# A change to a kernel

A Trainium2 kernel in Tile. Each change is traced through the code before it is run; then its result is given, and at the end why.

## The inputs

From the reference program:

~~~python
D_MODEL = 1024
BATCH = 1
SEQ = 256
DEPTH = 2
CHUNK = 64
Q_BLOCK = 128
NORM_EPS = 1e-6
NEG_INF = -1e30
N_EVEN = (DEPTH + 1) // 2
N_ODD = DEPTH // 2
RWKV_HEAD_DIM = 64
RWKV_WIDTH = D_MODEL // 2
RWKV_HEADS = RWKV_WIDTH // RWKV_HEAD_DIM
DECAY_LORA = 64
ICLR_LORA = 64
GATE_LORA = 160
RWKV_GN_EPS = 1e-5 * RWKV_HEAD_DIM
RWKV_SPLITS = (RWKV_WIDTH, 2 * RWKV_WIDTH, 3 * RWKV_WIDTH,
               3 * RWKV_WIDTH + DECAY_LORA, 3 * RWKV_WIDTH + DECAY_LORA + ICLR_LORA)
RWKV_COLS = 3 * RWKV_WIDTH + DECAY_LORA + ICLR_LORA + GATE_LORA
S5_WIDTH = D_MODEL - RWKV_WIDTH
S5_GROUP = 16
S5_GROUPS = S5_WIDTH // S5_GROUP
S5_STATE = 64
S5_DT_MIN = 1e-3
S5_DT_MAX = 1e-1
IN_COLS = RWKV_COLS + S5_WIDTH
MIX_WIDTH = RWKV_WIDTH + S5_WIDTH
DIFF_HEAD_DIM = 64
DIFF_V_DIM = 2 * DIFF_HEAD_DIM
DIFF_HEADS = D_MODEL // DIFF_V_DIM
DIFF_WIDTH = DIFF_HEADS * DIFF_V_DIM
MEM_LEN = 256
MEM_HEADS = 4
MEM_HEAD_DIM = D_MODEL // MEM_HEADS
D_FF = 2816
N_EXPERTS = 8
TOP_K = 2
def setup_inputs(seed=0):
    out = dict(first_inputs(seed))
    for name, value in second_inputs(seed + 1).items():
        if name != "x":
            out[name + "_2"] = value
    return out
def setup_inputs(seed=0):
    import zlib
    import numpy as np
    out = dict(_drawn_inputs(seed))
    spreads = {}
    factors = {'norm_xattn': 4.277,
     'norm_mem': 3.4,
     'xa_q_gain': 3.645,
     'xa_k_gain': 3.684,
     'rw_k_k': 7.463,
     's5_lam_re': 200.0,
     's5_b_glu': 2.719,
     'da_lam_q1': 25.817,
     'q_norm_2': 3.664,
     'conv_b_2': 5.832,
     'da_q_gain': 4.366,
     'da_k_gain': 4.727,
     'da_lam_k2': 4.632,
     'da_sub_gain': 4.121,
     'moe_b_router': 16.68}
    for name, (base, spread) in spreads.items():
        noise = np.random.default_rng([zlib.crc32(name.encode()), seed]).standard_normal(out[name].shape)
        drawn = base * np.exp(spread * noise) if base else spread * noise
        out[name] = jnp.asarray(drawn.astype(out[name].dtype))
    for name, factor in factors.items():
        out[name] = (out[name] * factor).astype(out[name].dtype)
    return out
~~~

## The kernel

This version passes the check below. Parts that the changes do not touch are left out, as marked.

~~~python
import math
from contextlib import ExitStack
from itertools import chain
import numpy as np
import concourse.bass as bass
import concourse.tile as tile
from concourse import mybir
from concourse._compat import with_exitstack
F32 = mybir.dt.float32
F32R = mybir.dt.float32r
AF = mybir.ActivationFunctionType
ALU = mybir.AluOpType
AX = mybir.AxisListType
PSUM = bass.MemoryType.PSUM
D = 1024
S = 256
KT = 8
D_FF = 2816
D_FF_EXPERT = 3584
# ... lines 20 to 28 left out
def mix(main, *others):
    todo, i, res = [(g, p) for g, p in others], 0, None
    def step(g):
        nonlocal res
        try:
            next(g[0])
        except StopIteration as e:
            todo.remove(g)
            res = e.value if g[0] is others[-1][0] else res
    for _ in main:
        for g in list(todo):
            if i in g[1]:
                step(g)
        i += 1
    while todo:
        for g in list(todo):
            step(g)
    return res
class Beside:
    def __init__(self):
        self.gens = []
    def add(self, gen):
# ... lines 51 to 63 left out
        self.tiles, self.per = tiles, tiles[0].shape[1]
    def __getitem__(self, ix):
        return self.tiles[ix[1] // self.per][(ix[0], ix[1] % self.per) + ix[2:]]
class Model:
    def __init__(self, ctx, tc, t):
# ... lines 69 to 73 left out
        self.gp = P("gain", 1)
        self.dram = P("dram", 2, space=bass.MemoryType.DRAM)
        self.ident = self.const.tile([128, 128], F32, name="ident")
# ... lines 77 to 86 left out
        self.tg, self.alias, self.np = "", {}, None
        self.floor, self.count, self.low = None, 0, 0
        self.pre = self.next_gain = self.hold = None
    def phase(self, name, nb=2, nacc=4, nps=0, nx=1):
        st = ExitStack()
        self.alias = {}
        Q = lambda n, b: st.enter_context(self.tc.tile_pool(name=name + n, bufs=b, space=PSUM, reuse_waits="tile"))
        self.ps, self.acc = Q("_ps", nps or 8 - nacc), Q("_acc", nacc)
        P = lambda n, b: st.enter_context(self.tc.tile_pool(name=name + n, bufs=b, reuse_waits="tile"))
        self.xtp, self.work, self.nb = P("_xt", nx), P("_work", 2), nb
        return st
    def weights(self, name, nw, nraw):
        st = ExitStack()
        P = lambda n, b: st.enter_context(self.tc.tile_pool(name=name + n, bufs=b, reuse_waits="tile"))
# ... lines 101 to 103 left out
    def more_raw(self, name, n):
        st = ExitStack()
        ring = self.ring
        self.own, self.more = ring, [st.enter_context(self.tc.tile_pool(name=name + "_raw", bufs=n, reuse_waits="tile"))] * n
# ... lines 108 to 110 left out
    def cc(self, name):
        c0, c1 = CC[name]
        return self.call[:, c0 - 128:c1 - 128]
    def pps(self, name, n):
        return self.ppt[:, self.pcol[name]:self.pcol[name] + n]
    def pp(self, name, i):
        return self.ppt[:, self.pcol[name] + i:self.pcol[name] + i + 1]
    def weight(self, src, a, b, then=None):
        nc, n = self.nc, a * b
        assert n <= 2048
        st = lambda i: ExitStack()
        if not self.tg:
            self.count += 1
            if self.count == 1 and self.hold:
                hold, self.hold = self.hold, None
                st = lambda i: self.tc.issue_after(hold[i].ins)
            if 1 < self.count <= 4 and self.floor:
                st = lambda i: self.tc.issue_after(self.floor[i].ins)
# ... lines 129 to 144 left out
    def fetch(self, src, a, b, pool=None):
# ... lines 146 to 154 left out
    def mm(self, out, lhsT, rhs, start, stop):
        self.nc.tensor.matmul(out, lhsT, rhs, start=start, stop=stop)
# ... lines 157 to 160 left out
    def bank(self):
        return self.ps.tile([128, 512], F32, name="ps")
    def accs(self, n=4):
        return [self.acc.tile([128, 512], F32, name="acc") for _ in range(n)]
    def split(self, h, l, src, scale=None):
        nc = self.nc
        if scale is None:
            return nc.scalar.copy(h, src), nc.vector.tensor_sub(l, src, h.bitcast(F32))
        return nc.scalar.activation(h, src, AF.Copy, scale=scale), nc.vector.scalar_tensor_tensor(l, src, scale, h.bitcast(F32), ALU.mult, ALU.subtract)
    def ntile(self, sh, name, bufs=2, dt=F32, pool=None):
        if pool is None and self.np is not None and not self.tg:
            return self.np.tile(sh, dt, name=name, bufs=NBUFS.get(name, 2))
        return (pool or self.work).tile(sh, dt, name=self.alias.get(name, self.tg + name), bufs=bufs)
# ... lines 174 to 180 left out
    def bcast(self, src, n, queue=None):
        g = self.gp.tile([128, 1024], F32, name="gain") if not self.tg and "gain" not in self.alias else self.ntile([128, 1024], "gain", self.nb)
# ... lines 183 to 185 left out
        self.nc.scalar.activation(out, src, AF.Square, accum_out=accum)
# ... lines 187 to 204 left out
    def norm_t(self, h, gain, parts=None, pre=None, tg=None):
# ... lines 206 to 242 left out
    def next_norm(self, block, h, order, hold=False):
# ... lines 244 to 251 left out
        both = dict(zip("ab", map(steps, range(2))))
# ... lines 253 to 256 left out
    def rows_out(self, accs, w, parts, first, last):
        todo = []
        for k0, k1, at in parts:
# ... lines 260 to 262 left out
        order = [(i, b, n) for i in range(m + 1) for b in range(2) for n in range(2)]
        for i, b, n in sorted(order, key=lambda e: e[1:]) if last else order:
            at, wt, k = todo[i]
# ... lines 266 to 293 left out
    def shifted(self, p, f, i, dst, n=128):
        nc = self.nc
        src = p[:n, f * 256:(f + 1) * 256]
        nc.scalar.activation(dst, src, AF.Copy, scale=self.omu[:n, i:i + 1])
        nc.vector.scalar_tensor_tensor(dst[:, 1:], src[:, :-1], self.pp("rw_mu", i)[:n], dst[:, 1:], ALU.mult, ALU.add)
    def hybrid_in(self, h, pool):
# ... lines 300 to 302 left out
        T = lambda name, sh: pool.tile(sh, F32, name=name)
        self.omu = T("omu", [128, 15])
        nc.vector.tensor_scalar(self.omu, self.ppt[:, self.pcol["rw_mu"]:self.pcol["rw_mu"] + 15], -1.0, 1.0, ALU.mult, ALU.add)
# ... lines 306 to 308 left out
        raw, *wt = (self.work.tile([128, KT, 32], dt, name="rw_" + n, bufs=1) for n, dt in (("ka", F32), ("LD", F32R), ("LO", F32R)))
        nc.sync.dma_start(raw, w[:, 1792:1824].rearrange("(k p) n -> p k n", p=128))
        self.split(*wt, raw)
# ... lines 312 to 314 left out
        for dst, base in ((k, 4), (r, 0), (v, 8)):
            for j in range(2):
                p = self.lin_t(w, (base + 2 * j) * 128, x)
                for f in range(2):
                    self.shifted(p, f, base + 2 * j + f, dst[:, 2 * j + f, :])
                if dst is v:
                    yield
            if dst is r:
                p = self.bank()
                for kk in range(KT):
                    self.mm3(p[:32, :S], tuple(y[:, kk, :] for y in wt), tuple(y[:, kk, :] for y in x), kk == 0, kk == KT - 1)
                self.shifted(p, 0, 14, gd2, 32)
# ... lines 327 to 333 stand in the diff
        wdad, gd1, gd2, zk, zr, zv, _ = z
        pool = self.work
        T = lambda name, sh, bufs=1: pool.tile(sh, F32, name="rw_" + name, bufs=bufs)
        lora, gup1, gup2 = T("lora", [128, 512]), T("g1", [128, 512]), T("g2", [32, 512])
        with self.tc.issue_after(self.floor[0].ins):
            nc.scalar.dma_start(lora[:64], t["rw_w_up"][0])
            nc.scalar.dma_start(lora[64:], t["rw_a_up"][0])
            nc.scalar.dma_start(gup1, t["rw_g_up"][0][:128])
# ... lines 342 to 346 left out
        nc.vector.tensor_scalar(oka, self.pps("rw_k_a", 4), -1.0, 1.0, ALU.mult, ALU.add)
        bc = lambda name: self.pps(name, 4)[:, :, None].to_broadcast([128, 4, 128])
        sel = self.cc("sel8").rearrange("p (i h) -> p i h", i=4)
        lw = math.exp(-0.5)
# ... lines 351 to 361 left out
        for hf in range(2):
# ... lines 363 to 397 left out
                nc.vector.tensor_tensor_scan(sig[:, i], self.cc("reset"), sig[:, i], 0.0, ALU.mult, ALU.add)
# ... lines 399 to 405 left out
            AR = T("AR", [128, 4, 2, 128])
# ... lines 407 to 417 left out
            LD, LO = T("LD", [128, 8, 64]), T("LO", [128, 8, 64])
            XK, MB = T("XK", [128, 8, 128]), T("MB", [128, 8, 128])
            mk = lambda n, c0, c1: self.cc(n)[:, None, c0:c1].to_broadcast([128, 4, c1 - c0])
            for src, isb in ((be, True), (ka, False)):
                for x in range(2):
                    yield
                    hs = slice(x * 64, x * 64 + 64)
                    p = self.accs(1)[0]
                    for i in range(4):
                        for c in range(2):
                            self.mm(p[c * 64:(c + 1) * 64, i * 128:(i + 1) * 128], src[hs, i, c * 64:(c + 1) * 64],
                                    AR[hs, i, :, c * 64:(c + 1) * 64], True, True)
                    p3 = p.rearrange("p (i t) -> p i t", i=4)
                    js = slice(x, 8, 2)
                    if isb:
                        nc.vector.tensor_mul(LD[:, js, :], p3[:, :, :64], mk("diag", 0, 64))
                        nc.vector.tensor_mul(LO[:, js, :], p3[:, :, :64], mk("off", 0, 64))
                        nc.vector.tensor_mul(MB[:, js, :64], p3[:, :, 64:], mk("tri", 64, 128))
                    else:
                        nc.vector.tensor_mul(XK[:, js, :], p3, mk("tri", 0, 128))
            yield
            d1 = self.dram.tile([8, 8, 16, 16], F32, name="rw_d1")
            d2 = self.dram.tile([2, 64, 16, 16], F32, name="rw_d2")
            Lp = T("Lp", [128, 8, 16])
            nc.vector.reduce_sum(Lp, LD.rearrange("p j (b t) -> p j t b", b=4), axis=AX.X)
            bounce.dma_start(d1.rearrange("j g s t -> (g s) j t"), Lp)
# ... lines 444 to 453 stand in the diff
                    yield
                q = tmp[:, :n * w].rearrange("p (t s) -> p t s", t=n)
                nc.vector.tensor_mul(q, Lc[:, s, s + 1:, None].to_broadcast([64, n, w]), Dm[:, s, None, :w].to_broadcast([64, n, w]))
# ... lines 457 to 463 stand in the diff
                bounce.dma_start(Dc[:, e], d2[e].rearrange("(j g) t s -> (g t) j s", j=8))
                for c in ((slice(0, 128),), (slice(0, 64), slice(64, 128)))[e]:
                    n = c.stop - c.start
                    dst = De0[c] if e == 0 else De1[c, :, c]
                    nc.vector.tensor_mul(dst.rearrange("p j (b s) -> p j b s", b=4),
                                         Dc[c, e, :, None, :].to_broadcast([n, 8, 4, 16]), bm[c].to_broadcast([n, 8, 4, 16]))
            yield
            RW = T("RW", [128, 8, 128])
            Kt, V = T("Kt", [128, 8, 64]), T("V", [128, 8, 64])
            for src, dst in ((lambda i: v[:, i, :], V), (lambda i: AR[:, i, 0, :], RW[:, :, :64]),
                             (lambda i: be[:, i, :], MB[:, :, 64:]), (lambda i: ka[:, i, :], Kt)):
                yield
                p = self.accs(1)[0]
                for i in range(4):
                    nc.tensor.transpose(p[:, i * 128:(i + 1) * 128], src(i), self.ident)
                nc.scalar.copy(dst, p.rearrange("p (j d) -> p j d", j=8))
# ... lines 480 to 484 left out
            self.mm(p, self.cc("heads"), a.rearrange("p i t -> p (i t)"), True, True)
# ... lines 486 to 514 left out
            G = RW
            for it in range(3):
                yield
                ps = both(MT, G)
                if it == 0:
                    G = T("G", [128, 8, 128])
# ... lines 521 to 523 left out
            ps = both(De1, G)
# ... lines 525 to 530 left out
            H = T("LD", [128, 2, 4, 64])
# ... lines 532 to 581 left out
            hb = lambda y: y[:, :, None].to_broadcast([128, 8, 64])
# ... lines 583 to 587 left out
            nc.scalar.activation(sq, o, AF.Square)
# ... lines 589 to 593 left out
            p = self.accs(1)[0]
            for i in range(4):
                nc.tensor.transpose(p[:, i * 128:(i + 1) * 128], o2[:, i * 128:(i + 1) * 128], self.ident)
            y = ka
            for i in range(4):
                nc.scalar.activation(y[:, i, :], p[:, i * 128:(i + 1) * 128], AF.Identity, bias=self.pp("rw_ln_b", i), scale=self.pp("rw_ln_w", i))
            nc.vector.tensor_add(y, y, a)
            nc.vector.tensor_mul(y, y, g)
# ... lines 602 to 621 stand in the diff
        V.tensor_mul(f, li, dt)
        V.tensor_scalar_mul(f, f, 1.0 / (2 * math.pi))
        R = 1.5 * 2.0 ** 23
        V.tensor_scalar(dt, f, R, -R, ALU.add, ALU.add)
# ... lines 626 to 744 stand in the diff
        ygh, ygl = (pool.tile([128, 4, S], F32R, name="z" + e) for e in "kr")
        self.split(ygh, ygl, yg)
        for c in range(2):
            wt = self.wcols(t["s5_w_glu"][0], c * 256, c * 256 + 256)
            p = self.bank()
            for f in range(2):
# ... lines 751 to 769 stand in the diff
                self.tc.tile_pool(name="s5ps", bufs=1, space=PSUM, reuse_waits="tile") as ps2:
# ... lines 771 to 777 stand in the diff
            brief = ExitStack()
            ssm = self.s5(z[-1], pool, brief.enter_context(self.tc.tile_pool(name="s5b", bufs=1, reuse_waits="tile")), ps2, yg)
            with self.tc.issue_after(self.floor[0].ins):
                nc.scalar.dma_start(self.call, t["c_all"][:, 128:])
# ... lines 782 to 792 stand in the diff
            parts += [(k, k + 2, [e[:, k:k + 2] for e in y]) for k in (0, 2)]
            accs = [self.bank(), self.bank()] + [ps2.tile([128, 512], F32, name="s5_p" + e) for e in ("", "y")]
            for i, e in enumerate((parts[:1], parts[1:2], parts[2:])):
                self.rows_out(accs, t["hy_w_out"][0], e, i == 0, i == 2)
            return self.residual(h, accs, True), kv
    def transpose4(self, src, dst, pt=None):
        nc = self.nc
        pt = self.bank() if pt is None else pt
        for j in range(2):
            for b in range(2):
                nc.tensor.transpose(pt[:, j * 256 + b * 128:j * 256 + (b + 1) * 128], src[:, b, j * 128:(j + 1) * 128], self.ident)
        nc.scalar.copy(dst, pt.rearrange("p (j t) -> p j t", j=2))
    def row_gain(self, src, n):
        g = self.work.tile([128, 256], F32, name=self.tg + "rgain")
        self.nc.scalar.dma_start(g[:, :n], src[None, :].to_broadcast([128, n]))
        return g
    def head_norm(self, p, gain):
        nc = self.nc
        ss = self.work.tile([128, 2], F32, name=self.tg + "hn_ss")
        xn = self.work.tile([128, 2, 256], F32, name=self.tg + "hn_x", bufs=self.nb)
# ... lines 813 to 818 left out
    def aside(self):
        st = ExitStack()
# ... lines 821 to 823 left out
    def within_aside(self, gen):
        while True:
            with self.aside():
                try:
                    next(gen)
                except StopIteration as e:
                    return e.value
            yield
# ... lines 832 to 840 left out
    def mem_kv(self, l, pre=None, tg=None):
        nc, t = self.nc, self.t
        x = self.norm_t(None, None, pre=pre or self.mem_norm(l), tg=tg)
        kg = self.row_gain(t["xa_k_gain"][l], 256)
        kv = self.dram.tile([128, 2, KT, 256], F32, name="kv")
        w = t["xa_w_kv"][l]
        m_kT = lambda: self.work.tile([128, 2, 256], F32, name=self.tg + "m_kT", bufs=self.nb)
        def put_k(hd, kn):
            o = m_kT()
            self.transpose4(kn, o)
            nc.scalar.dma_start(kv[:, 0, 2 * hd:2 * hd + 2, :], o)
        last = None
        for hd in range(4):
            kn = self.head_norm(self.lin(w, hd * 256, (hd + 1) * 256, x), kg)
            if last is not None:
                put_k(hd - 1, last)
            last = kn
            yield
        for hd in range(4):
            p = self.lin(w, D + hd * 256, D + (hd + 1) * 256, x)
            if hd == 0:
                put_k(3, last)
            o = m_kT()
            nc.scalar.copy(o, p.rearrange("p (b n) -> p b n", b=2))
            nc.scalar.dma_start(kv[:, 1, 2 * hd:2 * hd + 2, :], o)
            yield
        return kv
    def mem_attn(self, l, h, kv):
# ... lines 869 to 872 left out
        scale = 256 ** -0.5
# ... lines 874 to 876 left out
        W = lambda name, sh, bufs=2: self.work.tile(sh, F32, name="m_" + name, bufs=bufs)
        for hd in range(4):
# ... lines 879 to 881 left out
            sc = self.accs(1)[0].rearrange("p (b m) -> p b m", b=2)
# ... lines 883 to 904 left out
    def diff_attn(self, h):
        nc, t, V = self.nc, self.t, self.nc.vector
        W = lambda name, sh, dt=F32, bufs=2: self.work.tile(sh, dt, name="d_" + name, bufs=bufs)
        init = 0.8 - 0.6 * math.exp(-0.3)
        scale = 64 ** -0.5
# ... lines 910 to 921 left out
        sg = W("sg", [128, 1], bufs=1)
# ... lines 923 to 942 left out
        def attend(g, qT, kn, v):
# ... lines 944 to 946 left out
            sc = W("sc", [128, 2, 2, 384])
# ... lines 948 to 1001 left out
        for g in range(4):
# ... lines 1003 to 1010 left out
            if g == 1:
                with self.aside():
                    mn = self.mem_norm(1)
# ... lines 1014 to 1016 left out
        while True:
# ... lines 1018 to 1020 left out
            except StopIteration as e:
                kv = e.value
# ... lines 1023 to 1037 left out
    def swiglu(self, h):
# ... lines 1039 to 1042 left out
        def up(f):
            pg = self.lin_t(t["ff_w_gate"][0], f * 256, x)
            pu = self.lin_t(t["ff_w_up"][0], f * 256, x)
            sg = self.work.tile([128, 512], F32, name="sg")
# ... lines 1047 to 1066 left out
    def moe(self, h):
        nc, t, V = self.nc, self.t, self.nc.vector
        W = lambda name, sh, dt=F32, bufs=2: self.work.tile(sh, dt, name="e_" + name, bufs=bufs)
        E, FT = 8, D_FF_EXPERT // 512
# ... lines 1071 to 1082 left out
        cc = lambda n: mc[:, MC[n][0] - 256:MC[n][1] - 256]
# ... lines 1084 to 1096 left out
        T = lambda name: W(name, [128, 2, E], bufs=1)
        lg, o1, o2, gt, pos, rank = (T(n) for n in ("lg", "o1", "o2", "gt", "pos", "rank"))
        one = W("sel", [128, 2, E], F32R, bufs=1)
        sel = one.bitcast(F32)
        above, same = (W(n, [128, 2, E, E], bufs=1) for n in ("above", "same"))
        mi = W("mi", [128, 1], mybir.dt.int32, bufs=1)
        v2 = lambda name: W(name, [128, 2], bufs=1)
        m1, m2, g2 = v2("m1"), v2("m2"), v2("g2")
        all8 = lambda y: y[:, :, None].to_broadcast([128, 2, E])
        flat = lambda y: y.rearrange("p b e -> p (b e)")
# ... lines 1107 to 1125 left out
            V.tensor_mul(same, same, cc("before").rearrange("p (e f) -> p e f", e=E)[:, None].to_broadcast([128, 2, E, E]))
# ... lines 1127 to 1203 left out
        def experts(groups, s0):
# ... lines 1205 to 1246 left out
            with self.tc.manual_schedule(engines={nc.tensor.engine, nc.scalar.engine, nc.vector.engine}):
# ... lines 1248 to 1254 left out
                for q, (n, f) in enumerate(tiles):
# ... lines 1256 to 1268 left out
                    split = lambda: self.split(*at, pt.rearrange("p (j s) -> p j s", j=4))
# ... lines 1270 to 1304 left out
        cols = lambda w, c0, c1: (w[:, c0:c1].rearrange("(k p) n -> p k n", p=128), KT, c1 - c0)
# ... lines 1306 to 1313 left out
    def attn3(self, l, h):
        nc, t, V = self.nc, self.t, self.nc.vector
        W = lambda name, sh, dt=F32, bufs=2: self.work.tile(sh, dt, name="b_" + name, bufs=bufs)
# ... lines 1317 to 1320 left out
        cc = lambda n: hc[:, HC[n][0]:HC[n][1]]
        pp = W("pp", [128, 4], bufs=1)
# ... lines 1323 to 1338 left out
        src = self.rel[:, :, :]
# ... lines 1340 to 1342 left out
        def attend(kt, q, k, v, scale, bias, aug=None):
            sc = W("sc", [128, 2, 384])
# ... lines 1345 to 1382 left out
        two = lambda p: p.rearrange("p (b n) -> p b n", b=2)
# ... lines 1384 to 1407 left out
        nc.scalar.activation(f2, f2, AF.Exp, scale=-1.0)
        nc.scalar.activation(f2, f2, AF.Ln, bias=1.0)
        V.scalar_tensor_tensor(fg, fg, 0.0, f2, ALU.min, ALU.subtract)
        V.tensor_tensor_scan(fg, hc[:76, HC["one"][0]:HC["one"][1]].to_broadcast([76, S]), fg, 0.0, ALU.mult, ALU.add)
        fh, fq, fk = W("fh", [76, S], F32R, bufs=1), W("fq", [76, S], F32R, bufs=1), W("fk", [76, 3, S], F32R, bufs=1)
        fc = cc("fcol")[:76]
        nc.scalar.activation(fh, fg, AF.Copy, scale=8.0)
        fh = fh.bitcast(F32)
# ... lines 1416 to 1421 left out
        def latent():
# ... lines 1423 to 1459 left out
            co, si = cc("cos")[rs], cc("sin")[rs]
# ... lines 1461 to 1476 left out
        def heads(qk, v, kt0, bias, aug=None):
# ... lines 1478 to 1538 left out
    def conv_ffn(self, l, h):
# ... lines 1540 to 1547 left out
        def up(f):
            u = [self.work.tile([128, 2, S], F32, name=n) for n in ("cg", "cv")]
            for e in range(2):
                p = self.lin_t(t["w_up_2"][l], e * D_FF + f * 256, x).rearrange("p (f t) -> p f t", f=2)
                for j in range(2):
                    blk = e * nb // 2 + 2 * f + j
                    dst = u[e][:, j]
# ... lines 1555 to 1571 left out
def tile_model(ctx, tc, t, out, first="mix0", last="conv1"):
# ... lines 1573 to 1578 left out
    kv = None
    todo = PHASES[PHASES.index(first):PHASES.index(last) + 1]
    wst, extra, more = None, ExitStack(), 0
    gains = {"mem": "norm_xattn", "ff": "norm_ffn", "mix": "norm_mix", "hyb": "ln_mix_pre_2", "conv": "ln_ffn_pre_2"}
    for ph, nxt in zip(todo, todo[1:] + [None]):
# ... lines 1584 to 1599 left out
        if ph == "mix0":
            h, kv = m.hybrid_mix(h)
            continue
        with m.phase(ph, **SIZES.get(ph, {})):
            if ph.startswith("mem"):
                l = int(ph[-1])
                if kv is None:
                    kv = run(m.mem_kv(l))
                h = m.mem_attn(l, h, kv)
                if nxt == "moe":
                    m.moe_early(EARLY)
                kv = None
            if ph == "mix1":
                h, kv = m.diff_attn(h)
# ... lines 1614 to 1621 left out
    extra.close()
    for b in range(2):
        for n in range(2):
            c = slice(n * 512, (n + 1) * 512)
            (nc.sync, nc.scalar)[n].dma_start(out[0][b * 128:(b + 1) * 128, c], h[:, b, c])
def layouts(a):
    def cols(v):
        v = np.asarray(v, np.float32).ravel()
# ... lines 1630 to 1639 stand in the diff
    rows = lambda v: np.repeat(v.reshape(4, 8, 64).transpose(1, 0, 2).reshape(8, 256), 16, 0)
    out["s5_par"] = np.ascontiguousarray(np.concatenate([e for v in per for e in (cols(v), rows(v))], 1))
    w, bf = np.asarray(a["w_in_2"]), np.asarray(a["b_f_2"])
    misc, pp = np.zeros((2, D, 128), np.float32), np.zeros((2, 128, 4), np.float32)
    for c in range(0, 12, 3):
        for j in range(2):
            misc[:, :, 64 * j + c:64 * j + c + 3] = w[:, :, 2720 + j::2]
            pp[:, 64 * j + c:64 * j + c + 3, 0] = bf[:, j::2]
    misc[:, :, 96:] = w[:, :, 1536:1568]
    pp[:, :, 1:3] = np.asarray(a["q_norm_2"]).reshape(2, 2, 128).transpose(0, 2, 1)
    pp[:, :, 3] = np.asarray(a["kv_norm_2"])
    out["hyb_misc"], out["hyb_pp"] = misc, pp
    out["conv_pp"] = np.stack([np.concatenate([cols(v) for v in (*w, b)], 1)
                               for w, b in zip(np.asarray(a["conv_w_2"]), np.asarray(a["conv_b_2"]))])
    return out
PP = [("rw_mu", 15), ("rw_w0", 4), ("rw_a0", 4), ("rw_k_k", 4), ("rw_k_a", 4), ("rw_r_k", 4), ("rw_ln_w", 4), ("rw_ln_b", 4),
      ("s5_d", 4), ("s5_b_glu", 4),
      ("da_q_gain", 1), ("da_k_gain", 1), ("da_sub_gain", 1)]
def const_tiles():
    p = np.arange(128)[:, None]
    q = np.arange(64)[None, :]
    s = p % 64
    c = {}
    c["ident"] = np.eye(128)
    c["tri"] = np.concatenate([s < q, s <= q], 1)
    c["diag"] = (s < q) & (s // 16 == q // 16)
    c["sel8"] = (2 * (np.arange(32)[None, :] // 8) + p // 64) == np.arange(32)[None, :] % 8
    c["heads"] = p // 64 == np.arange(128)[None, :] // 64
    c["gpar"] = (p // 16) % 2 == np.arange(128)[None, :] // 64
# ... lines 1669 to 1678 stand in the diff
    r = np.arange(128)[:, None]
    c = {}
    diag = np.where(np.arange(128)[None, :] <= r, 0.0, NEG)
    c["mask"] = np.concatenate([diag, np.zeros((128, 128)), diag], 1)
    rot = np.zeros((128, 32))
    for m in range(32):
        rot[64 + (m + 16) % 32, m] = -1.0 if m < 16 else 1.0
    c["rot"] = rot
    inv = f32(10000.0) ** (-np.arange(16, dtype=f32) / f32(16))
    ang = (np.arange(S, dtype=f32)[None, :] * inv[:, None]).astype(f32)
# ... lines 1689 to 1692 left out
    c["fcol"] = np.concatenate([qh, kh | kl, ql, -1.0 * kh, qh | ql, -1.0 * kl], 1)
    c["fsel"] = (r % 64 < 12) & (r % 64 % 3 == np.arange(3)[None, :])
    c["one"] = np.ones((128, 1))
    return c
def moe_tiles():
    r, c = np.arange(128)[:, None], {}
    c["tri"] = r < np.arange(128)[None, :]
    c["ones"] = np.ones((128, 128))
    c["slot"] = np.tile(1 + np.arange(256)[None, :], (128, 1))
    c["fold"] = r % 8 == np.arange(8)[None, :]
    c["before"] = np.tile((np.arange(8)[None, :] < np.arange(8)[:, None]).reshape(1, 64), (128, 1))
    return c
MC, MCN = {}, 0
# ... lines 1706 to 1714 left out
HC, HCN = {}, 0
# ... lines 1716 to 1718 left out
CC = {}
# ... lines 1720 to 1743 left out
~~~

## The check

Each version is built for the chip and then run in the instruction-level simulator with its race detector on. The run must end, and the outputs must be finite and agree with the reference within bounds. A version can fail by a data race, a semaphore race, a deadlock, NaN or inf, wrong values, a read of memory that it has not written, or a refusal by the build. The simulator fills memory that was never written with NaN and refuses most reads of bytes that still belong to an earlier tile. Tile gives a tile its slot at its first write; tiles of one tag take their slots in the order in which the code first writes them, while other ready work may be reordered; a deadlock over slots is found when the kernel is built. The race detector takes semaphore waits and drains, with what follows from them, as order. Queue order serves between TensorE's matmuls and transposes, except in the row-tile case below; on another engine it does not order a compute instruction's write after an earlier compute instruction's read, whatever the distance. It also counts as data races, when nothing orders them, two engines on one PSUM bank and 32-partition quadrant, reads included; two matmuls from different row tiles of one tiling mode into one bank and quadrant; and two Pool instructions in which different Q7 cores both read or both write the same 16 partitions, the cores being counted from each operand's start partition. A wait on an engine's compute instruction covers its earlier compute instructions. Most reads of SBUF or PSUM bytes last written under another tensor's name are refused, padding included.

## Change 1, to the kernel above

~~~diff
--- before.py
+++ after.py
@@ -327,7 +327,8 @@
                 yield
         for j in range(2):
             p = self.lin_t(w, 1824 + j * 256, x)
-            nc.scalar.copy(u[:, 2 * j:2 * j + 2, :], p.rearrange("p (f t) -> p f t", f=2))
+            for f in range(2):
+                nc.scalar.copy(u[:, 2 * j + f].rearrange("p (v m) -> p v m", v=4), p[:, f * 256:(f + 1) * 256].rearrange("p (m v) -> p v m", v=4))
             yield
     def rwkv(self, z, ya):
         nc, t = self.nc, self.t
@@ -444,10 +445,10 @@
             Lc = T("Lc", [64, 16, 16])
             bounce.dma_start(Lc.rearrange("p s t -> p (s t)"), d1.rearrange("j g s t -> (j g) (s t)"))
             DE = T("DE", [64, 2, 16, 16])
-            tmp = T("Lt", [64, 64])
+            tmp = T("Lp", [64, 64])
             Dm = DE[:, 0]
-            with self.tc.issue_after(self.floor[1].ins):
-                nc.vector.tensor_copy(Dm, self.cc("i16")[:64].rearrange("p (t s) -> p t s", t=16))
+            nc.gpsimd.memset(Dm, 0.0)
+            nc.gpsimd.memset(Dm.rearrange("p t s -> p (t s)")[:, ::17], 1.0)
             for s in range(15):
                 n, w = 15 - s, s + 1
                 if s % 4 == 0:
@@ -457,7 +458,7 @@
                 nc.vector.tensor_sub(Dm[:, s + 1:, :w], Dm[:, s + 1:, :w], q)
             nc.vector.tensor_copy(DE[:, 1], Dm.rearrange("p t s -> p s t"))
             bounce.dma_start(d2.rearrange("e p t s -> p e (t s)"), DE.rearrange("p e t s -> p e (t s)"))
-            Dc = T("Dc", [128, 2, 8, 16])
+            Dc = T("Lc", [128, 2, 8, 16])
             De0 = T("sig", [128, 8, 64])
             bm = self.cc("bmask").rearrange("p (b s) -> p b s", b=4)[:, None]
             for e in range(2):
@@ -602,20 +603,21 @@
             self.split(ya[0][:, :, tt], ya[1][:, :, tt], y)
     def s5(self, u, pool, brief, ps, yg):
         nc, t = self.nc, self.t
-        T = lambda name, sh, bufs=1: pool.tile(sh, F32, name="s5_" + name, bufs=bufs)
-        V = nc.vector
-        H = S // 2
+        T = lambda name, sh: pool.tile(sh, F32, name="s5_" + name)
+        W = lambda name, sh: self.work.tile(sh, F32, name="rw_" + name, bufs=1)
+        V, G = nc.vector, nc.gpsimd
+        M = S // 4
         N = 272
-        par = self.work.tile([128, 1024], F32, name="rw_G", bufs=1)
+        par = W("G", [128, 1024])
         nc.scalar.dma_start(par[:, :3 * N], t["s5_par"])
         lr, li, dt = (par[:, e * N:(e + 1) * N] for e in range(3))
-        tmp = self.work.tile([128, 1024], F32, name="rw_RW", bufs=1)
+        tmp = W("RW", [128, 1024])
         r, f = tmp[:, :N], tmp[:, N:2 * N]
-        m1, m2, q1, q2 = (tmp[:, 2 * N + e * 16:2 * N + (e + 1) * 16] for e in range(4))
-        sico = self.work.tile([128, 1024], F32, name="rw_AR", bufs=1)[:, :2 * N].rearrange("p (e n) -> p e n", e=2)
+        m1, m2 = (tmp[:, 2 * N + e * 16:2 * N + (e + 1) * 16] for e in range(2))
+        sico = W("AR", [128, 1024])[:, :2 * N].rearrange("p (e n) -> p e n", e=2)
         si, co = sico[:, 0], sico[:, 1]
-        keep = T("keep", [128, 3, 16])
-        fh, fl, r2 = (keep[:, e] for e in range(3))
+        keep = T("keep", [128, 7, 16])
+        fh, fl, r4, q1, q2, ck, sk = (keep[:, e] for e in range(7))
         nc.scalar.activation(dt, dt, AF.Exp)
         V.tensor_mul(r, lr, dt)
         nc.scalar.activation(r, r, AF.Exp)
@@ -626,119 +628,154 @@
         V.tensor_sub(f, f, dt)
         V.tensor_scalar(fh, f[:, :16], 1536.0, -1536.0, ALU.add, ALU.add)
         V.tensor_sub(fl, f[:, :16], fh)
-        V.tensor_mul(r2, r[:, :16], r[:, :16])
-        self.sincos(f, sico, N)
+        V.tensor_mul(r4, r[:, :16], r[:, :16])
+        V.tensor_mul(r4, r4, r4)
+        self.sincos(f, (si, co))
         V.tensor_mul(co, co, r)
         V.tensor_mul(si, si, r)
         a = slice(0, 16)
+        V.tensor_copy(ck, co[:, a])
+        V.tensor_copy(sk, si[:, a])
         lr, li = lr[:, a], li[:, a]
         cm = dt[:, a]
-        V.tensor_scalar_add(cm, co[:, a], -1.0)
+        V.tensor_scalar_add(cm, ck, -1.0)
         V.tensor_mul(m1, lr, lr)
         V.tensor_mul(m2, li, li)
         V.tensor_add(m1, m1, m2)
         V.reciprocal(m1, m1)
         V.tensor_mul(q1, cm, lr)
-        V.tensor_mul(m2, si[:, a], li)
+        V.tensor_mul(m2, sk, li)
         V.tensor_add(q1, q1, m2)
         V.tensor_mul(q1, q1, m1)
-        V.tensor_mul(q2, si[:, a], lr)
+        V.tensor_mul(q2, sk, lr)
         V.tensor_mul(m2, cm, li)
         V.tensor_sub(q2, q2, m2)
         V.tensor_mul(q2, q2, m1)
-        C = [T(n, [128, 16, 32], 2) for n in ("w1", "w2")]
-        Bs = [self.work.tile([128, 16, 32], F32, name="rw_" + n, bufs=1) for n in ("Kt", "V")]
-        for x, n in zip(C + Bs, ("s5_cT_re", "s5_cT_im", "s5_b_re", "s5_b_im")):
-            nc.gpsimd.memset(x, 0.0)
-            src = (t[n][0] if n in ("s5_b_re", "s5_b_im") else t[n]).rearrange("(q g) p i -> g p q i", g=2)
+        def times(E, dst, x, y, cr, ci, sg, name):
+            for d, z, w, sub in ((dst[0], x, y, sg > 0), (dst[1], y, x, sg < 0)):
+                c = T(name, [128] + list(x.shape[1:]))
+                E.tensor_tensor(d, z, cr, ALU.mult)
+                E.tensor_tensor(c, w, ci, ALU.mult)
+                E.tensor_tensor(d, d, c, ALU.subtract if sub else ALU.add)
+        LB = [W(n, [128, 4, 4, 64]) for n in ("XK", "MB")]
+        for e, n in enumerate(("re", "im")):
+            nc.scalar.dma_start(LB[e][:, 0], t["s5_bT_" + n].rearrange("(j g) i p -> (g i) j p", g=8))
+        ext = lambda x: x[:, 16:].rearrange("p (j s) -> p j s", j=4)
+        for k in range(3):
+            times(V, (LB[0][:, k + 1], LB[1][:, k + 1]), LB[0][:, k], LB[1][:, k], ext(co), ext(si), 1, "R4")
+        B = brief.tile([128, 4, 4, 2, 128], F32, name="B")
+        for e in range(2):
+            for x in range(2):
+                nc.scalar.activation(B[:, :, :, e, x * 64:(x + 1) * 64], LB[e].rearrange("p v j s -> p j v s"), AF.Copy,
+                                     scale=self.cc("gpar")[:, x * 64:x * 64 + 1])
+        Bs = [W(n, [128, 16, 32]) for n in ("Kt", "V")]
+        for x, n in zip(Bs, ("s5_b_re", "s5_b_im")):
+            G.memset(x, 0.0)
+            src = t[n][0].rearrange("(q g) p i -> g p q i", g=2)
             for g in range(2):
                 nc.scalar.dma_start(x[g * 64:(g + 1) * 64, :, g * 16:(g + 1) * 16], src[g])
-        Bt, Lt = (brief.tile([128, 4, 2, 64], F32, name=n) for n in ("Bt", "Lt"))
-        for e, n in enumerate(("re", "im")):
-            nc.scalar.dma_start(Bt[:, :, e], t["s5_bT_" + n].rearrange("(j g) i p -> (g i) j p", g=8))
-        def times(dst, x, y, cr, ci, sg):
-            c1 = T("st", [128, 512])[:, :math.prod(x.shape[1:])]
-            c1 = c1.rearrange("p (a b) -> p a b", a=x.shape[1])
-            V.tensor_mul(dst[0], x, cr)
-            V.tensor_mul(c1, y, ci)
-            (V.tensor_sub if sg > 0 else V.tensor_add)(dst[0], dst[0], c1)
-            V.tensor_mul(dst[1], y, cr)
-            c2 = T("st", [128, 512])[:, :math.prod(x.shape[1:])]
-            c2 = c2.rearrange("p (a b) -> p a b", a=x.shape[1])
-            V.tensor_mul(c2, x, ci)
-            (V.tensor_add if sg > 0 else V.tensor_sub)(dst[1], dst[1], c2)
-        ext = lambda x: x[:, 16:].rearrange("p (j s) -> p j s", j=4)
-        times((Lt[:, :, 0], Lt[:, :, 1]), Bt[:, :, 0], Bt[:, :, 1], ext(co), ext(si), 1)
-        Cc, CL = (brief.tile([128, 16, 2, 32], F32, name=n) for n in ("Cc", "CL"))
-        b32 = lambda x: x[:, a, None].to_broadcast([128, 16, 32])
-        times((Cc[:, :, 0], Cc[:, :, 1]), C[0], C[1], b32(q1), b32(q2), 1)
-        V.tensor_scalar_mul(Cc[:, :, 1], Cc[:, :, 1], -1.0)
-        times((CL[:, :, 0], CL[:, :, 1]), Cc[:, :, 0], Cc[:, :, 1], b32(co), b32(si), -1)
-        K0 = T("K0", [128, 4, 32])
+        C = [T(n, [128, 16, 16]) for n in ("w1", "w2")]
+        for x, n in zip(C, ("s5_cT_re", "s5_cT_im")):
+            nc.scalar.dma_start(x, t[n].rearrange("(q g) p o -> q (g p) o", g=2).rearrange("q n o -> n q o"))
+        by_i = lambda x: x.rearrange("p (j i) o -> p i j o", i=4)
+        coef = lambda x: x.rearrange("p (j i) -> p i j", i=4)[:, :, :, None].to_broadcast([128, 4, 4, 16])
+        LC = pool.tile([128, 4, 4, 2, 4, 16], F32, name="y")
+        times(G, (LC[:, :, :, 0, 0], LC[:, :, :, 1, 0]), by_i(C[0]), by_i(C[1]), coef(q1), coef(q2), 1, "K")
+        G.tensor_scalar(LC[:, :, :, 1, 0], LC[:, :, :, 1, 0], -1.0, None, ALU.mult)
+        for k in range(3):
+            times(G, (LC[:, :, :, 0, k + 1], LC[:, :, :, 1, k + 1]), LC[:, :, :, 0, k], LC[:, :, :, 1, k], coef(ck), coef(sk), -1, "K")
+        LX = brief.tile([128, 4, 2, 4, 32], F32, name="LX")
+        G.memset(LX, 0.0)
+        def spread(i):
+            for x in range(2):
+                g = slice(64 * x, 64 * x + 64)
+                nc.scalar.copy(LX[g, :, :, :, 16 * x:16 * x + 16].rearrange("p j e d o -> p (j e d) o"),
+                               LC[g, i].rearrange("p j e d o -> p (j e d) o"))
+        sc = self.gp.tile([128, 16 * M], F32, name="gain"), T("sc", [128, 16 * M])
+        y, z = W("G", [128, 16, M]), W("RW", [128, 16, M])
+        tm = self.cc("time")[:, None, :].to_broadcast([128, 16, M])
+        G.tensor_tensor(y, tm, fh[:, :, None].to_broadcast([128, 16, M]), ALU.mult)
+        V.tensor_scalar(z, y, R, -R, ALU.add, ALU.add)
+        G.tensor_tensor(y, y, z, ALU.subtract)
+        G.tensor_tensor(z, tm, fl[:, :, None].to_broadcast([128, 16, M]), ALU.mult)
+        G.tensor_tensor(y, y, z, ALU.add)
+        self.sincos(y.rearrange("p q m -> p (q m)"), sc)
+        skip = T("skip", [128, 4, 32])
+        for i in range(4):
+            g = slice(32 * i, 32 * i + 32)
+            G.tensor_tensor(skip[g], self.ident[g, None, g].to_broadcast([32, 4, 32]),
+                            self.pps("s5_d", 4)[g, :, None].to_broadcast([32, 4, 32]), ALU.mult)
+        yield
+        K = T("K", [128, 4, 4, 32])
         p = ps.tile([128, 512], F32, name="s5_p")
-        for q in range(16):
-            rows = slice(32 * (q % 4), 32 * (q % 4) + 32)
+        for i in range(4):
+            spread(i)
+            for j in range(4):
+                for e in range(2):
+                    self.mm(p[32 * i:32 * i + 32, j * 128:(j + 1) * 128], Bs[e][:, 4 * j + i, :], LX[:, j, e].rearrange("p d o -> p (d o)"),
+                            e == 0, e == 1)
+            if i == 3:
+                nc.scalar.copy(K, p.rearrange("p (j d o) -> p j d o", j=4, d=4))
+                G.tensor_tensor(K[:, :, 0], K[:, :, 0], skip, ALU.add)
+            yield
+        uv = u.rearrange("p j (v m) -> p j v m", v=4)
+        by = lambda x, i: x.rearrange("p (j i m) -> p i j m", i=4, j=4)[:, i]
+        w1, w2, py = None, None, None
+        for i in range(5):
+            if i:
+                h = i - 1
+                terms = ((0, w1[:, 0]), (1, w1[:, 1]), (1, w2[:, 0]), (0, w2[:, 1]))
+                for v in range(4):
+                    for n, (cx, x) in enumerate(terms):
+                        for j in range(4):
+                            c = (h + j) % 4
+                            o = py[32 * c:32 * c + 32, h % 2, v]
+                            if v < 3:
+                                self.mm(o[:, 1:], LX[:, j, cx, v + 1, :], x[:, j, :-1], False, False)
+                            else:
+                                self.mm(o, LX[:, j, cx, 0, :], x[:, j], False, n == 3)
+                if h == 1:
+                    half = T("half", [128, 512])
+                    nc.scalar.copy(half, py.rearrange("p x v m -> p (x v m)"))
+            if i == 4:
+                break
+            rows = slice(32 * i, 32 * i + 32)
+            spread(i)
+            if i % 2 == 0:
+                py = ps.tile([128, 512], F32, name="s5_py").rearrange("p (x v m) -> p x v m", x=2, v=4)
+            for d in range(4):
+                for j in range(4):
+                    c = (i + j) % 4
+                    o = py[32 * c:32 * c + 32, i % 2]
+                    if d < 3:
+                        self.mm(o[:, d:3], K[rows, j, d, :], uv[rows, j, :3 - d], d == 0, False)
+                    else:
+                        self.mm(o[:, 3], skip[rows, j], uv[rows, j, 3], False, False)
+            pw = ps.tile([128, 512], F32, name="s5_p").rearrange("p (e j m) -> p e j m", e=2, j=4)
             for e in range(2):
-                self.mm(p[rows, (q // 4) * 32:(q // 4 + 1) * 32], Bs[e][:, q, :], Cc[:, q, e, :], e == 0, e == 1)
-        nc.scalar.copy(K0, p[:, :128].rearrange("p (j o) -> p j o", j=4))
-        two = lambda x: x.rearrange("p (m e) -> p e m", e=2)
-        for j0 in (0, 2):
-            B = T("B", [128, 2, 2, 2, 128])
-            for x in range(2):
-                for v, src in enumerate((Lt, Bt)):
-                    V.tensor_mul(B[:, x, v].rearrange("p e (x s) -> p e x s", x=2), src[:, j0 + x, :, None, :].to_broadcast([128, 2, 2, 64]),
-                                 self.cc("gpar").rearrange("p (x s) -> p x s", x=2)[:, None].to_broadcast([128, 2, 2, 64]))
-            uj = [two(u[:, j0 + x]) for x in range(2)]
-            py = ps.tile([128, 512], F32, name="s5_py").rearrange("p (x e m) -> p x e m", x=2, e=2)
-            for i in range(4):
-                yield
-                rows = slice(32 * i, 32 * i + 32)
-                qs = [4 * (j0 + x) + i for x in range(2)]
-                y = T("ty", [128, 2, H])
-                for x, q in enumerate(qs):
-                    z = y[:, x]
-                    V.tensor_scalar(z, self.cc("time"), fh[:, q:q + 1], R, ALU.mult, ALU.add)
-                    V.tensor_scalar_add(z, z, -R)
-                    V.scalar_tensor_tensor(z, self.cc("time"), fh[:, q:q + 1], z, ALU.mult, ALU.subtract)
-                    V.scalar_tensor_tensor(z, self.cc("time"), fl[:, q:q + 1], z, ALU.mult, ALU.add)
-                sc = T("sc", [128, 2, S], 2)
-                self.sincos(y.rearrange("p x m -> p (x m)"), sc, S)
-                sb, cb = (sc[:, e, None, :].to_broadcast([128, 2, S]) for e in range(2))
-                p = ps.tile([128, 512], F32, name="s5_p").rearrange("p (e t) -> p e t", e=2)
-                for e in range(2):
-                    for x in range(2):
-                        for v in range(2):
-                            self.mm(p[:, e, x * H:(x + 1) * H], B[rows, x, v, e, :], uj[x][rows, v, :], v == 0, v == 1)
-                w1, w2 = T("w1", [128, 2, S], 2), T("w2", [128, 2, S], 2)
-                V.tensor_mul(w1, p, cb)
-                V.tensor_mul(w2, p, sb)
-                V.tensor_add(w1[:, 0], w1[:, 0], w2[:, 1])
-                V.tensor_sub(w1[:, 1], w1[:, 1], w2[:, 0])
-                st = T("st", [128, 512]).rearrange("p (e t) -> p e t", e=2)
-                for e in range(2):
-                    for x, q in enumerate(qs):
-                        ms = slice(x * H, (x + 1) * H)
-                        V.tensor_tensor_scan(st[:, e, ms], r2[:, q:q + 1].to_broadcast([128, H]), w1[:, e, ms], 0.0, ALU.mult, ALU.add)
-                V.tensor_mul(w1, st, cb)
-                V.tensor_mul(w2[:, 0], st[:, 0], sc[:, 0])
-                V.scalar_tensor_tensor(w2[:, 1], st[:, 1], -1.0, sc[:, 0], ALU.mult, ALU.mult)
-                terms = ((0, w1[:, 0]), (1, w1[:, 1]), (1, w2[:, 0]), (0, w2[:, 1]))
-                for e in range(2):
-                    for n in range(e - 1, 4):
-                        for x, q in enumerate(qs):
-                            o = py[32 * (i ^ 2 * x):32 * (i ^ 2 * x) + 32, x, e]
-                            if n < 0:
-                                self.mm(o, K0[rows, j0 + x, :], uj[x][rows, 0, :], True, False)
-                                continue
-                            cx, z = terms[n]
-                            z = z[:, x * H:(x + 1) * H]
-                            if e:
-                                self.mm(o, Cc[:, q, cx, :], z, n == 0, n == 3)
-                            else:
-                                self.mm(o[:, 1:], CL[:, q, cx, :], z[:, :-1], False, n == 3)
-            for x, r, p in ((0, slice(0, 128), slice(0, 128)), (1, slice(0, 64), slice(64, 128)), (1, slice(64, 128), slice(0, 64))):
-                V.scalar_tensor_tensor(uj[x][r], uj[x][r], self.pp("s5_d", j0 + x)[r], py[p, x], ALU.mult, ALU.add)
-        nc.scalar.activation(yg, u, AF.Gelu_apprx_tanh)
+                for j in range(4):
+                    for v in range(4):
+                        self.mm(pw[:, e, j], B[rows, j, 3 - v, e, :], uv[rows, j, v], v == 0, v == 3)
+            R4 = T("R4", [128, 4, M])
+            G.tensor_tensor(R4, self.cc("reset")[:, None, :M].to_broadcast([128, 4, M]), r4[:, i::4, None].to_broadcast([128, 4, M]), ALU.mult)
+            R4 = R4.rearrange("p j m -> p (j m)")
+            sj, cj = (by(x, i) for x in sc)
+            sb, cb = (x[:, None].to_broadcast([128, 2, 4, M]) for x in (sj, cj))
+            w1, w2 = (T(n, [128, 2, 4, M]) for n in ("w1", "w2"))
+            V.tensor_mul(w1, pw, cb)
+            V.tensor_mul(w2, pw, sb)
+            V.tensor_add(w1[:, 0], w1[:, 0], w2[:, 1])
+            V.tensor_sub(w1[:, 1], w1[:, 1], w2[:, 0])
+            flat = lambda x: x.rearrange("p j m -> p (j m)")
+            for e in range(2):
+                V.tensor_tensor_scan(flat(w2[:, e]), R4, flat(w1[:, e]), 0.0, ALU.mult, ALU.add)
+            V.tensor_mul(w1, w2, cb)
+            V.tensor_mul(w2[:, 0], w2[:, 0], sj)
+            V.scalar_tensor_tensor(w2[:, 1], w2[:, 1], -1.0, sj, ALU.mult, ALU.mult)
+            yield
+        two = lambda x: x.rearrange("p (x n) -> p x n", x=2)
+        nc.scalar.activation(yg[:, :2], two(half), AF.Gelu_apprx_tanh)
+        nc.scalar.activation(yg[:, 2:], py.rearrange("p x v m -> p x (v m)"), AF.Gelu_apprx_tanh)
     def s5_glu(self, yg, pool):
         nc, t, V, out = self.nc, self.t, self.nc.vector, []
         T = lambda name, sh, dt=F32: pool.tile(sh, dt, name="s5_" + name)
@@ -751,19 +788,20 @@
                 for k in range(4):
                     self.mm3(p[:, f * 256:(f + 1) * 256], tuple(w[:, k, f * 128:(f + 1) * 128] for w in wt),
                              (ygh[:, k, :], ygl[:, k, :]), k == 0, k == 3)
-            sg = pool.tile([128, 2, S], F32, name="s5_st")
+            sg = pool.tile([128, 2, S], F32, name="s5_K")
             for f in range(2):
                 nc.scalar.activation(sg[:, f], p[:, f * 256:(f + 1) * 256], AF.Sigmoid, bias=self.pp("s5_b_glu", 2 * c + f))
             V.tensor_mul(sg, sg, yg[:, 2 * c:2 * c + 2, :])
-            out.append([pool.tile([128, 2, S], F32R, name="s5_w" + e, bufs=2) for e in "12"])
-            self.split(*out[-1], sg)
+            out.append([pool.tile([128, 2, S], F32R, name="s5_" + e) for e in (("w1", "w2"), ("half", "sc"))[c]])
+            self.split(*(x.rearrange("p f (m v) -> p f v m", v=4) for x in out[-1]), sg.rearrange("p f (v m) -> p f v m", v=4))
         return out
-    def sincos(self, f, sc, n):
+    def sincos(self, f, sc):
         nc = self.nc
-        nc.scalar.activation(sc[:, 0], f, AF.Sin, scale=math.pi, bias=self.cc("mpi4"))
-        nc.scalar.activation(sc[:, 1], f, AF.Sin, scale=math.pi)
-        nc.scalar.activation(sc, sc, AF.Square)
-        nc.scalar.activation(sc, sc, AF.Identity, bias=1.0, scale=-2.0)
+        nc.scalar.activation(sc[0], f, AF.Sin, scale=math.pi, bias=self.cc("mpi4"))
+        nc.scalar.activation(sc[1], f, AF.Sin, scale=math.pi)
+        for x in sc:
+            nc.scalar.activation(x, x, AF.Square)
+            nc.scalar.activation(x, x, AF.Identity, bias=1.0, scale=-2.0)
     def hybrid_mix(self, h):
         nc, t = self.nc, self.t
         with self.phase("mix0", 1, nps=2), self.tc.tile_pool(name="mix0", bufs=1, reuse_waits="tile") as pool, \
@@ -771,7 +809,6 @@
             n = t["c_all"].shape[1] - 128
             self.call = pool.tile([128, n], F32, name="call")
             self.alias = {"xn": "rw_XK", "xn1": "rw_MT"}
-            y = [pool.tile([128, 4, S], F32R, name="y" + e) for e in "hl"]
             proj = self.hybrid_in(h, pool)
             z = next(proj)
             yg = z[-1]
@@ -782,11 +819,13 @@
             next(proj)
             with self.tc.issue_after(self.floor[0].ins), self.tc.issue_after(self.floor[1].ins):
                 next(ssm)
+            y = pool.tile([128, 2, 4, S], F32R, name="y")
+            y = [y[:, 0], y[:, 1]]
             self.alias = {"xn": "rw_XK", "xn1": "rw_MT", "gain": "rw_MB"}
             mn = self.mem_norm(0)
             self.alias = {}
-            at = (2, 5, 7, 9, 13, 20, 27, 34, 41, 45, 55, 61, 64, 75, 77), (21, 28, 35, 39, 49, 56, 65, 73, 76)
-            kv = mix(self.rwkv(z, y), (chain(proj, ssm), at[0]), (self.within_aside(self.mem_kv(0, mn, "")), at[1]))
+            at = (2, 5, 7, 9), (4, 6, 8, 10, 13, 19, 25, 31, 37), (16, 22, 28, 34, 43, 50, 57, 65, 73)
+            kv = mix(self.rwkv(z, y), (proj, at[0]), (ssm, at[1]), (self.within_aside(self.mem_kv(0, mn, "")), at[2]))
             brief.close()
             self.np = self.ctx.enter_context(self.tc.tile_pool(name="norm", bufs=2, side="right", reuse_waits="tile"))
             parts = [(4 + 2 * i, 6 + 2 * i, e) for i, e in enumerate(self.s5_glu(yg, pool))]
@@ -1630,10 +1669,16 @@
         v = np.concatenate([v, np.zeros(-len(v) % 128, np.float32)])
         return v.reshape(-1, 128).T
     src = {k: cols(a[k]) for k, _ in PP if k in a}
+    i, c, r = np.ogrid[:4, :4, :32]
+    order = (128 * ((c - i) % 4) + 32 * i + r).ravel()
+    src["s5_b_glu"] = cols(np.asarray(a["s5_b_glu"]).ravel()[order])
     src["da_q_gain"], src["da_k_gain"] = (cols(np.tile(np.asarray(a[k])[0], 2)) for k in ("da_q_gain", "da_k_gain"))
     out = {"pp_all": np.ascontiguousarray(np.concatenate([src[k] for k, _ in PP], 1))}
     for k, w in PP:
         assert src[k].shape[1] == w, k
+    out["s5_w_glu"] = np.ascontiguousarray(np.asarray(a["s5_w_glu"])[:, order][:, :, order])
+    rows = np.concatenate([np.arange(512), 512 + order])
+    out["hy_w_out"] = np.ascontiguousarray(np.asarray(a["hy_w_out"])[:, rows])
     for k in ("s5_b_re", "s5_b_im", "s5_c_re", "s5_c_im"):
         out[k[:4] + "T" + k[4:]] = np.ascontiguousarray(np.asarray(a[k])[0].transpose(0, 2, 1))
     per = [np.asarray(a[k])[0] for k in ("s5_lam_re", "s5_lam_im")] + [np.repeat(np.asarray(a["s5_log_dt"])[0][:, None], 64, 1)]
@@ -1669,10 +1714,9 @@
     c["off"] = (s < q) & (s // 16 != q // 16)
     c["bmask"] = s // 16 == q // 16
     c["i64"] = s == q
-    c["i16"] = np.tile(np.eye(16).reshape(1, 256), (128, 1))
     c["reset"] = np.tile(np.arange(128) % 64 != 0, (128, 1))
     c["mpi4"] = np.full((128, 1), -math.pi / 4)
-    c["time"] = np.tile(2 * np.arange(128), (128, 1))
+    c["time"] = np.tile(4 * np.arange(64), (128, 1))
     return c
 def hyb_tiles():
     f32 = np.float32
~~~

### Trace

1. Hunks in order.
- 327: `u` is copied out of PSUM with time permuted to (v m), v=4.
- 444: `tmp` takes tag `rw_Lp`; `Dm` is made by two `nc.gpsimd.memset` calls.
- 457: `Dc` takes tag `rw_Lc`.
- 602: `s5` is rewritten for stride 4. New tiles include `LB` (rw_XK, rw_MB), `B`, `LC` (tag "y"), `LX`, `sc`, `skip`, `K`, `R4`, `half`. PSUM tags `s5_p` and `s5_py` have one slot each in `ps2`.
- 751: `s5_glu` takes tags s5_K, s5_w1, s5_w2, s5_half, s5_sc; `sincos` takes a pair.
- 771, 782: `y` becomes one tile of tag "y"; new interleave points.
- 1630, 1669: channel order on the host; `i16` is dropped; `time` is 4·arange(64).

2. Tags in `rwkv`. The last printed read of `Lp` is the DMA to `d1`, ahead of the first write of `tmp`. The last printed read of `Lc` is in the `s` loop, which ends before `DE` goes to `d2` and `Dc` is loaded. Neither reuse forms a cycle. The stride `::17` over 256 elements hits 0, 17, …, 255, the 16 diagonal entries. Both memsets start at partition 0, so each Q7 core writes the same partitions in both.

3. Tag "y". `LC` has 4·4·2·4·16 = 2048 floats, as does `y` with 2·4·256. `LC` is written in the first `next(ssm)`. It is last read by `spread(3)` in trip 3 of the main loop, at point 31. The first printed write of `y` is the `split` that ends a half of `rwkv`; the points run to 73. The code order is LC then y, so the slot passes on in order.

4. Count of `ssm` steps. One yield ends the prologue, four belong to the K loop and four to trips 0 to 3; trip 4 ends the generator. After the prologue nine steps remain, and `at[1]` holds nine points. `u` is written in the j loop of hunk 327, and `ssm` first reads it at its fifth point, 13. The four `proj` points are 2, 5, 7, 9, all before that.

5. The `skip` loop on GpSimd. With `g` = 0:32, 32:64, 64:96, 96:128, each instruction writes its own partitions of `skip` and reads its own of `ident` and `ppt`. No 16 partitions are touched by two of the four. Against earlier Pool work: the prologue's Pool instructions read `C`, `keep`, `LC`, the temporaries of `times`, `y`, `z` and the `time` columns, and none of them reads `ident` or `ppt`. The later `G.tensor_tensor(K[:, :, 0], K[:, :, 0], skip, …)` starts at partition 0. It reads partitions 32:64 with cores 2 and 3, while the write counted from partition 32 used cores 0 and 1. That is a true dependency, which Tile guards with a wait. Whether left-out lines hold other Pool reads of `ident` cannot be seen.

6. K loop. For i=0, j=0, `mm(p[0:32, 0:128], Bs[0][:, 0, :], LX[:, 0, 0], True, False)` is followed at once by e=1. Each group of two closes before the next `start`. The Trainium skill, "PSUM — Partial Sum Buffer", says a first matmul clears the written bits of bank and quadrant but not the data, so finished columns survive. All operands span 128 partitions, a single row tile. The copy to `K` comes after all 32 matmuls, and the whole bank has been written by then.

7. Direct terms, trip 0. `o = py[32c:32c+32, 0]` with c=j. d=0 writes v 0:3 with start. d=1 and d=2 add onto v 1:3 and v 2:3. d=3 writes v 3 without start onto bits cleared at d=0, so it overwrites. The carried terms of h=0 are issued at the head of trip 1 and add onto set bits. The starts of trip 1 (x=1) come after them and clear only bits, so x=0 stays intact. The copy to `half` is in trip 2, before the new `py` is made. Does v=3 count K0 twice? It receives `skip`·u3 plus LX[d=0]·state, and the state holds B·u3. So `K[:, :, 0]`, which includes skip, serves only v<3, and nothing is counted twice.

8. Row tiles into `py`. The direct terms take `K[rows, j, d, :]` and `uv[rows, …]`, 32 rows by 32 columns at row tile i. In trip 0 they write quadrant c=j from row tile 0. In trip 1 they write quadrant (1+j)%4 from row tile 1, into the same tile, since `py` is made only when `i % 2 == 0`. So every quadrant of one bank gets writes from row tiles 0 and 1 of the 32×32 mode. The Trainium skill, "PSUM — Partial Sum Buffer", says software has to synchronise different row tiles on one bank, and Tile gives two TensorE instructions queue order only. Is there an order through semaphores? The old code shared `py` across i, but each i had its own quadrant for given x. With `i ^ 2x` it met quadrant 0 from rows 0 (x=0) and rows 2 (x=1), so the case is resolved by following waits, in step 9.

9. The chain. On TensorE in trip 0 the direct terms come first, then the `pw` matmuls. `V.tensor_mul(w1, pw, cb)` waits on the last `pw` matmul, and a wait covers the earlier instructions of that engine in issue order. The carried matmuls of trip 1 wait on VectorE for `w1` and `w2`. The direct terms of trip 1 are written after them and accumulate or start on the same tile. Tile keeps same-bank writers of `py` in order, so they issue after that wait. The remaining condition is that the trip-0 direct terms issue before the `pw` matmuls, and the scheduler may reorder ready work. A second chain does not need that: the carried matmuls read `LX` from `spread(0)`, and `spread(1)` on ScalarE overwrites `LX` only after waiting on them, but the direct terms of trip 1 do not read `LX`. That chain therefore does not reach them. The first chain carries the order: `K` is ready long before, and program order puts the direct terms ahead of `pw`. Trips 2 and 3 repeat the pattern.

10. `pw`. A fresh `s5_p` tile is made per trip, from one row tile, and its release waits on the VectorE readers. The groups run v=0..3 and close one after another in disjoint 64-column blocks. Only VectorE reads it.

11. `LX` content. `spread(i)` in trip i comes after the carried terms of h=i−1, which need `spread(i−1)`. The off-group columns keep the memset zeros.

12. Temporaries. `times` on G uses tag s5_K with one slot, all written before `K`. On V it uses s5_R4 at [128,4,64], the size of `R4`. `C` (s5_w1, s5_w2) is read once before `w1` and `w2` are written. `y, z` take rw_G and rw_RW after `par` and `tmp`; `q1, q2` were moved from `tmp` into `keep`. `LB` gives up rw_XK and rw_MB before `mem_norm` takes them. `sc[0]` holds the one "gain" slot until trip 3, and `mem_norm(0)` uses the alias rw_MB instead.

13. Values. Trip h leaves channel block j, rows h, at quadrant (h+j)%4 of `yg[:, h]`. The host `order` gives 128·((c−i)%4)+32i+r, which matches. The scan over flat (j m) is cut by `reset[:64]`, zero at m=0. With `s5_lam_re` scaled by 200, r stays finite. The final `split` undoes the (v m) order.

14. Operands and space. `w2[:, 1]` and `sj` are 3-D inputs to `scalar_tensor_tensor`; the Trainium skill does not say whether a strided `sj` is refused. GpSimd touches no PSUM. `B` takes 16 KiB, `LX` 4 KiB and `sc` 4 KiB, against the removed 8 KiB of `brief` tiles and several double buffers. The total cannot be formed from the printed lines.

15. Weighing. No fault is certain on the printed lines. The riskiest new access is the pair of row-tile writes into one `py` bank, closed by `V.tensor_mul(w1, pw, cb)` and the carried matmuls that wait on `w1`. Space comes next, and the partial-partition Pool work after it. The forecast is a pass, with a race as the likeliest alternative.

Verdict before the run: it passes the check (chance of passing: 57 in 100).

### Result

The version passed the check. It also gave the right result on a Trainium2 chip.

## Why change 1 passed

A near version failed with a data race:

~~~text
PsumBankConflict: PSUM bank conflict (core 0): PE WRITE(s5_py_1147) and the earlier PE WRITE(s5_py_1147) both use PSUM bank 7, partitions 32-63, and nothing orders them: the earlier instruction is PE instruction #598 and engine PE is only synchronized with PE instructions through #584. PSUM collision: two Tensor Engine matmuls from different row tiles (stationary operands at SBUF partitions 0 and 32, tiling mode 32x32) write the same PSUM bank quadrant (partitions 32-63 and 32-63) without ordering. The PE array runs different row tiles of one tiling mode concurrently; on trn2 this is NRT error 1004 (PSUM_COLLISION) at 4 or more fp32 columns per matmul and silently wrong sums at 1-2 columns.
[cut]
~~~

From that version to this one:

~~~diff
--- before.py
+++ after.py
@@ -723,11 +723,4 @@
         w1, w2, py = None, None, None
         for i in range(5):
-            if i < 4:
-                rows = slice(32 * i, 32 * i + 32)
-                pw = ps.tile([128, 512], F32, name="s5_p").rearrange("p (e j m) -> p e j m", e=2, j=4)
-                for e in range(2):
-                    for j in range(4):
-                        for v in range(4):
-                            self.mm(pw[:, e, j], B[rows, j, 3 - v, e, :], uv[rows, j, v], v == 0, v == 3)
             if i:
                 h = i - 1
@@ -747,4 +740,5 @@
             if i == 4:
                 break
+            rows = slice(32 * i, 32 * i + 32)
             spread(i)
             if i % 2 == 0:
@@ -753,5 +747,14 @@
                 for j in range(4):
                     c = (i + j) % 4
-                    self.mm(py[32 * c:32 * c + 32, i % 2, d:], K[rows, j, d, :], uv[rows, j, :4 - d], d == 0, False)
+                    o = py[32 * c:32 * c + 32, i % 2]
+                    if d < 3:
+                        self.mm(o[:, d:3], K[rows, j, d, :], uv[rows, j, :3 - d], d == 0, False)
+                    else:
+                        self.mm(o[:, 3], skip[rows, j], uv[rows, j, 3], False, False)
+            pw = ps.tile([128, 512], F32, name="s5_p").rearrange("p (e j m) -> p e j m", e=2, j=4)
+            for e in range(2):
+                for j in range(4):
+                    for v in range(4):
+                        self.mm(pw[:, e, j], B[rows, j, 3 - v, e, :], uv[rows, j, v], v == 0, v == 3)
             R4 = T("R4", [128, 4, M])
             G.tensor_tensor(R4, self.cc("reset")[:, None, :M].to_broadcast([128, 4, M]), r4[:, i::4, None].to_broadcast([128, 4, M]), ALU.mult)
~~~

The weakest place is the `py` bank. It is made only when `i % 2 == 0`, so the 32×32 direct terms of trips 0 and 1 (and of 2 and 3) write it from different row tiles. Trip 0 with j=1 and trip 1 with j=0 both land on c=1, partitions 32-63. The rule stands in the message and in the Trainium skill, "PSUM — Partial Sum Buffer": queue order does not separate two row tiles of one tiling mode on one bank and quadrant, so a wait or an explicit drain has to.

The order of lines supplies it. The `pw` matmuls follow the direct terms. `V.tensor_mul(w1, pw, cb)` waits on them, and that wait covers earlier TensorE instructions. The carried matmuls of the next trip wait on VectorE for `w1` and `w2` and precede that trip's direct terms in the queue.

The near version wrote the `pw` block at the head of the trip, under `if i < 4:`. The VectorE wait then covered TensorE only up to `pw`, and the direct terms came later. The message fits: stationary operands at partitions 0 and 32, earlier instruction #598, synchronised only through #584. The pair is that trip 0 and trip 1 pair: only in those two trips does `rows` start at partitions 0 and 32.

The `o[:, d:3]` and `skip[rows, j]` lines also differ; their part alone was not run.

The trace in hindsight. Step 9 decided it, with the chain from `pw` through `w1` to the carried matmuls.

Step 5 is true of the printed lines in "none of them reads `ident` or `ppt`", but it tests by tensor, while the check's rule speaks of the same 16 partitions. The pass, not the step, shows that the `skip` loop does not race with earlier Pool work.

Step 9 rested on a guess about the builder, "Tile keeps same-bank writers of `py` in order", and on program order surviving scheduling. Steps 2, 4 and 12 rested partly on left-out lines.

Step 14 is false in "the removed 8 KiB of `brief` tiles": `Bt` and `Lt` took 2 KiB each and `Cc` and `CL` 4 KiB each, 12 KiB in all. The pass settles the doubts of step 14 on space and on the strided `sj`, and shows the scheduled order kept the chain in this build.

To carry over. When matmuls from different row tiles of one tiling mode share a PSUM bank and quadrant across loop trips, look for an explicit drain between them or follow a semaphore chain from the first tile's last write, or a TensorE compute instruction issued after it, to the second tile's first write, or one issued before it. Moving a matmul block within the trip can cut that chain without touching the writes.
